# A change to a kernel

A Trainium2 kernel in raw Bass. Each change is traced through the code before it is run; then its result is given, and at the end why.

## The inputs

From the reference program:

~~~python
D_MODEL = 1024
BATCH = 1
SEQ = 512
DEPTH = 1
DEC_BATCH = 8
DEC_SEQ = 8
PAST_LEN = 2048
PAGE_SIZE = 128
CONV_DIM = 512
CONV_WIDTH = 31
N_HEADS = 8
QK_NOPE = 64
QK_ROPE = 32
QK_HEAD = QK_NOPE + QK_ROPE
V_HEAD = 64
Q_LORA = 384
KV_LORA = 256
ROPE_BASE = 10000.0
SCALE = QK_HEAD ** -0.5
Q_BLOCK = 128
D_FF = 2816
EPS = 1e-6
IN_SPLITS = (2 * CONV_DIM,
             2 * CONV_DIM + Q_LORA,
             2 * CONV_DIM + Q_LORA + KV_LORA,
             2 * CONV_DIM + Q_LORA + KV_LORA + QK_ROPE,
             2 * CONV_DIM + Q_LORA + KV_LORA + QK_ROPE + D_MODEL)
IN_COLS = 2 * CONV_DIM + Q_LORA + KV_LORA + QK_ROPE + 2 * D_MODEL
kernel_name = 'macaron_conv_mla_gated_hybrid_step'
~~~

The reference program's inputs, by name, type and shape:

~~~text
x_prompt: float32 [1, 512, 1024]
x_sample: float32 [8, 8, 1024]
cache_ckv: float32 [1, 160, 128, 256]
cache_kpe: float32 [1, 160, 128, 32]
state_conv: float32 [1, 8, 30, 512]
page_table: int32 [8, 16]
norm_ffn1: float32 [1, 1024]
ffn1_w_gu: float32 [1, 1024, 5632]
ffn1_w_down: float32 [1, 2816, 1024]
norm_mix: float32 [1, 1024]
w_in: float32 [1, 1024, 3744]
conv_w: float32 [1, 31, 512]
conv_b: float32 [1, 512]
conv_ln_g: float32 [1, 512]
conv_ln_b: float32 [1, 512]
w_conv_out: float32 [1, 512, 1024]
q_a_norm: float32 [1, 384]
w_uq: float32 [1, 384, 768]
kv_a_norm: float32 [1, 256]
w_uk: float32 [1, 256, 8, 64]
w_uv: float32 [1, 256, 8, 64]
q_head_norm: float32 [1, 96]
k_head_norm: float32 [1, 96]
w_attn_out: float32 [1, 512, 1024]
w_out: float32 [1, 1024, 1024]
norm_ffn2: float32 [1, 1024]
ffn2_w_gu: float32 [1, 1024, 5632]
ffn2_w_down: float32 [1, 2816, 1024]
~~~

## The kernel

This version passes the check below. Parts that the changes do not touch are left out, as marked.

~~~python
from contextlib import ExitStack
import numpy as np
import concourse.bass as bass
from concourse import mybir
F32 = mybir.dt.float32
F32R = mybir.dt.float32r
I32 = mybir.dt.int32
ALU = mybir.AluOpType
ACT = mybir.ActivationFunctionType
AX = mybir.AxisListType.X
ds = bass.ds
P = 128
D = 1024
KD = D // P
TP, NS, DS_ = 512, 8, 8
TS = NS * DS_
T = TP + TS
HALF = T // 2
PT_TILES = TP // P
# ... lines 20 to 27 left out
CT = C // P
W = 31
PRE = W - 1
H, DN, DR, DV = 8, 64, 32, 64
DH = DN + DR
QL, KL = 384, 256
LAT = QL + KL + DR
LATC = -(-LAT // P)
PAST, PAGE = 2048, 128
NP = PAST // PAGE
SCALE = float(DH) ** -0.5
# ... lines 39 to 42 left out
EXT = EXT_S + NS * SEG
HQ = H * DS_
# ... lines 45 to 48 left out
RAWS, HIS = 4, 2
# ... lines 50 to 73 left out
def layer(nc, x_t, cols_in, pages_t, pages_in, pages_k, state_conv, page_table, w, const, out):
    ctx = ExitStack()
    with ctx:
# ... lines 77 to 86 left out
        def sem(name):
            return ctx.enter_context(nc.semaphore(name))
# ... lines 89 to 173 left out
        s_buf = place("s_buf", [P, 2, NP + 1, HQ], F32, S2 + 4 * CT * EXT)
        cT_hi = place("cT_hi", [P, 2, 2 * KL], F32R, S2 + 22656)
        cT_lo = place("cT_lo", [P, 2, 2 * KL], F32R, S2 + 26752)
# ... lines 177 to 181 left out
        c_nat = place("c_nat", [P, 2, NP, KL + DR], F32, A0)
        assert 8 * NP * (KL + DR) <= S1 - A0
# ... lines 184 to 187 left out
        RING = 8
        c_ring = place("c_ring", [P, RING, KL], F32, S3)
        kpeT = place("kpeT", [P, 2, P], F32, rstd_at)
# ... lines 191 to 198 left out
        p_two = place("p_two", [P, NP + 1, 2, HQ], F32R, ring_at)
        PAGE_COLS = KL + 2
        HI_SLOT = 2080
        c_hi = [place(f"c_hi{j}", [P, 2, PAGE_COLS], F32R, at) for j, at in enumerate((
            ring_at + 4 * (NP + 1) * 2 * HQ, hi_at, hi_at + HI_SLOT, tb_at + 4 * NS * NP))]
        c_lo = place("c_lo", [P, 2, NP, KL + DR], F32R, A0)
# ... lines 205 to 228 left out
        def up_block(f, u):
            return early_rows if isinstance(u, int) and u == 0 else up_rows
# ... lines 231 to 237 left out
        def x_part(t):
            return next(i for i, (a, b) in enumerate(X_PARTS) if a <= t < b)
# ... lines 240 to 254 left out
        gate_in, up_in = [sem(f"gate_in{b}") for b in range(2)], sem("up_in")
        w7_sum, w7_hi, w7_lo, up2_lo, w7_used = (sem(n) for n in ("w7_sum", "w7_hi", "w7_lo", "up2_lo", "w7_used"))
        part_read, c_done, gate_act, plain_lo_done = (sem(n) for n in ("part_read", "c_done", "gate_act", "plain_lo_done"))
# ... lines 258 to 264 stand in the diff
        pool_step = sem("pool_step")
        ss_done, lat_inv, lat_root, lat_norm, kpe_done = (sem(n) for n in ("ss_done", "lat_inv", "lat_root", "lat_norm", "kpe_done"))
        q_roped, head_sq, head_red, q_gained, k_full, head_inv, head_root = (sem(n) for n in (
# ... lines 268 to 270 left out
        half_used, y_gated = sem("half_used"), sem("y_gated")
        masked, maxed, den_done = sem("masked"), sem("maxed"), sem("den_done")
# ... lines 273 to 280 stand in the diff
            return c_ring[:, at:at + 2, :].rearrange("p t c -> p (t c)")
        ct_hi, ct_lo = sem("ct_hi"), sem("ct_lo")
        page_mm, page_sq, page_red = (sem(n) for n in ("page_mm", "page_sq", "page_red"))
        pe_scored, scores_copied, scores_read = (sem(n) for n in ("pe_scored", "scores_copied", "scores_read"))
        q_hi_done, q_split = sem("q_hi_done"), sem("q_split")
        kpe_sq, kpe_red, kinv_done, kroot_done, new_copied, max_done, max_tr, diag_done, max_mm, shifted, p_done, p_summed, pages_used, lat_mm, lat_scaled, lat_tr, lat_read = (
            sem(n) for n in ("kpe_sq", "kpe_red", "kinv_done", "kroot_done", "new_copied", "max_done", "max_tr", "diag_done",
                             "max_mm", "shifted", "p_done", "p_summed", "pages_used", "lat_mm", "lat_scaled", "lat_tr", "lat_read"))
# ... lines 289 to 302 left out
        def stage(eng, h):
            for m, (dst, src) in enumerate(((q_head, q_nat), (k_head, k_nat))):
                inv = head_ss[:, m, 0:PT_TILES, ds(h, 1)].broadcast_to([P, PT_TILES, DH])
                ins = eng.tensor_tensor(dst[:, :, :], src[:, 0:PT_TILES, ds(h, 1), :].rearrange("p i h d -> p i (h d)"), inv, ALU.mult)
            ins.then_inc(staged, 1)
# ... lines 308 to 342 left out
        def of(u, m, c):
            return m * u + c if isinstance(u, int) else u[0] * (2 * m) + (m * u[1] + c)
        def set_uses(f, u, b, more):
            return 32 * (f * ((SEVEN[0] + 1 - b) // 2) + more) + (16 * (u - b) if isinstance(u, int) else u[0] * 32 + 16 * (u[1] - b))\
                if isinstance(u, int) else u[0] * 32 + (16 * (u[1] - b) + 32 * (f * ((SEVEN[0] + 1 - b) // 2) + more))
# ... lines 348 to 357 left out
        def load_chunk(sp, n, r, src, k0, k1, col, width, wait=True):
# ... lines 359 to 362 left out
            for a, b in ((k0, mid), (mid, k1)):
                sp.dma_start(dst[:, a - k0:b - k0, :], src[:, a:b, ds(col, width)]).then_inc(w_in_sem[r], 16)
        def arrived(n, r):
            return 32 * (n // RAWS + 1) if isinstance(n, int) else (n - r) * (32 // RAWS) + 32
# ... lines 367 to 371 left out
        def split_lo(pool, n, r, size):
            pool.wait_ge(w_hi_done, n + 1)
            for c in range(4):
                part = slice(c * size // 4, (c + 1) * size // 4)
                ins = pool.tensor_tensor(w_lobuf[:, r, part], w_rawbuf[:, r, part],
                                         w_hibuf[:, r % HIS, part].bitcast(F32), ALU.subtract)
            ins.then_inc(w_lo_done, 1)
        def half_product(pe, r, s, h, kts, hi, lo):
            for i, k in enumerate(kts):
# ... lines 381 to 383 left out
                for j, (a, b) in enumerate(((wh, hi), (wh, lo), (wl, hi))):
# ... lines 385 to 387 left out
        def product(pe, r, s, kts, hi, lo, width=P, w0=0, first=True, last=True, wait_k=None):
            for i, k in enumerate(kts):
# ... lines 390 to 394 left out
                for j, (a, b) in enumerate(((wh, hi), (wh, lo), (wl, hi))):
# ... lines 396 to 401 left out
        assert LAT - KEY_TILE * P == DR
        def key_parts(n):
            return w_hibuf[:, n % HIS, 0:2 * KD * DR].rearrange("p (k j c) -> p k j c", j=2, c=DR)
        def key_raw(n):
            return w_rawbuf[:, n % RAWS, 0:KD * DR].rearrange("p (k c) -> p k c", c=DR)
        def sequences(eng, seq):
            seq(0, 0, 1, False, True)
            with eng.Fori(0, NS // 2 - 2) as i:
# ... lines 410 to 412 left out
            seq(NS - 2, 0, NS // 2, True, True)
            seq(NS - 1, 1, NS // 2, True, False)
# ... lines 415 to 421 stand in the diff
            return not isinstance(s, int) or s <= STACKED
# ... lines 423 to 429 stand in the diff
            if stacked(r + 1):
# ... lines 431 to 436 stand in the diff
            return (s, t) if isinstance(s, int) else (None, t)
        def kpe_page(s, g):
# ... lines 439 to 450 left out
        def k_cols(b):
            return slice(SQ, KQ) if b == 0 else slice(0, KN)
        def s_cols(b):
            return slice(0, SQ) if b == 0 else slice(KN, KQ)
        def q_cols_of(b):
            return slice(0, SQ) if b == 0 else slice(SQ + KN, KQ + SQ)
        def queries(s):
            return q_lat[:, :, ds(s, 1), :, :].rearrange("p k s h q -> p k (s h q)")
        @block.sync
        def _(sp):
# ... lines 461 to 487 left out
            def load_seven(f, wv, u, b):
                col = of(u, P, PLAIN[f] * P)
                first = isinstance(u, int)
                for slot, k0 in ((GATE1, 0), (GATE2, KH)):
# ... lines 492 to 494 left out
                    sp.dma_start(dst, wv[:, k0:k0 + KH, ds(col, P)]).then_inc(gate_in[b], 16)
                if not first or u or f:
                    sp.wait_ge(up2_lo, unit_sums(f, u, 1, 0))
                for half, k0 in enumerate((0, KH)):
                    dst = up_block(f, u)[:, half, :].rearrange("p (k c) -> p k c", c=P)
                    sp.dma_start(dst, wv[:, k0:k0 + KH, ds(of(u, P, PLAIN[f] * P + DFF), P)]).then_inc(up_in, 16)
# ... lines 501 to 559 left out
            sp.dma_start(out["kpe_s"][0].rearrange("s t c -> (s t) c"), lat[0:TS, PT_TILES, QL + KL:LAT]).then_inc(stored, 16)
            sp.wait_ge(rows_done, 2 * NT)
            sp.dma_start(pages[:, :], page_table.rearrange("(a s) p -> a (s p)", a=1)).then_inc(state_in, 16)
# ... lines 563 to 613 stand in the diff
            sp.wait_ge(ct_lo, NS * PAIRS)
            sp.dma_start(w_uv[:, :, :], w["w_uv"][0].rearrange("(k p) h d -> p k (h d)", p=P)).then_inc(late_in, 16)
            sp.wait_ge(page_mm, NS * NP)
            sp.wait_ge(pe_scored, NS * (NP // 4))
# ... lines 618 to 636 left out
            for h in range(2):
                half = slice(h * HALF, (h + 1) * HALF)
                sp.wait_ge(x_done, 4 * KD + h)
                sp.dma_start(yv[:, KD - 1, half], xT[:, KD - 1, half]).then_inc(stored, 16)
            sp.wait_ge(stored, 16 * (CT + 5) + 16 * (KD + 1))
        @block.gpsimd
        def _(pool):
# ... lines 644 to 647 left out
            for n in range(2):
                pool.wait_ge(w_hi_done, n + 1)
                for c in range(4):
                    part = slice(c * KD * P // 4, (c + 1) * KD * P // 4)
                    pool.tensor_tensor(w_lobuf[:, n, part], w_rawbuf[:, n, part], w_hibuf[:, n, part].bitcast(F32), ALU.subtract)\
# ... lines 653 to 670 left out
            pool.tensor_tensor(key_parts(n)[:, :, 1, :], key_raw(n), key_parts(n)[:, :, 0, :].bitcast(F32), ALU.subtract).then_inc(w_lo_done, 1)
            pool.wait_ge(w_lo_done, n_gate)
            pool.tensor_tensor(add_parts[:, :], ident[0:2 * DR, 0:DR], ident[0:2 * DR, DR:2 * DR], ALU.add)
# ... lines 674 to 676 left out
            for c in range(4):
                part = slice(c * KD * P // 4, (c + 1) * KD * P // 4)
                ins = pool.tensor_tensor(w_lobuf[:, n_gate % RAWS, part], w_rawbuf[:, n_gate % RAWS, part],
                                         w_hibuf[:, n_gate % HIS, part].bitcast(F32), ALU.subtract).then_inc(w_piece, 1)
# ... lines 681 to 689 left out
            def link(ins):
                steps[0] += 1
                ins.then_inc(pool_step, 1)
# ... lines 693 to 700 left out
            pool.sem_inc(pages_used, EARLY_PAIRS)
            for i in range(NT):
# ... lines 703 to 705 left out
                pool.tensor_copy(k_nat[0:n, i, :, DN:DH], lat[0:n, i, None, QL + KL:LAT].broadcast_to([n, H, DR])).then_inc(k_full, 1)
# ... lines 707 to 730 left out
            pool.memset(s_buf[TS:P, :, NP, :], MASKED).then_inc(filled, 1)
            pool.wait_ge(filled, 5)
            for part in (p_two[TS:P, NP, :, :], new_hi[TS:P, :], new_lo[TS:P, :]):
# ... lines 734 to 741 left out
            pool.tensor_tensor(new_lo[0:TS, :], c_new[:, :], new_hi[0:TS, 0:KL].bitcast(F32), ALU.subtract).then_inc(filled, 1)
            pool.wait_ge(filled, 17)
            def split_pair(r, b, j):
                two = slice(2 * j, 2 * j + 2)
                pool.wait_ge(p_done, high_made(r, j))
# ... lines 747 to 771 stand in the diff
            for t in range(1, KD):
                n = n_merge + t
                split_lo(pool, n, n % RAWS, KD * P)
# ... lines 775 to 780 left out
        def _(act):
# ... lines 782 to 788 left out
            def x_parts(v, t, c, gain, x_hi=x_hi):
                act.wait_ge(x_done, t + (KD * v + 1))
                act.wait_ge(acc_done, t + (KD * v - 1))
                tile = xT[:, ds(t, 1), :]
                act.activation(sq[:, c % 2:c % 2 + 1, :], tile, ACT.Square).then_inc(sq_done, 1)
                act.activation(x_hi[:, ds(t, 1), :], tile, ACT.Copy, scale=cols[:, ds(t + gain, 1)]).then_inc(xh_done, 1)
# ... lines 795 to 805 left out
            def weight_hi(f, u, b, slot):
                if isinstance(u, int) and u == 1:
                    act.wait_ge(w_used, (n_ffn1_up, n_ffn2_up)[f] + 2 * PLAIN[f])
                elif not (isinstance(u, int) and u == 0):
# ... lines 810 to 820 left out
            def first_part(f, u):
                act.wait_ge(w7_used, unit_sums(f, u, 7, 1))
                if f or not (isinstance(u, int) and u == 0):
# ... lines 824 to 828 left out
            def seven(f, u, b, nxt):
                for slot in HI_ORDER[:2]:
                    weight_hi(f, nxt, 1 - b, slot)
                first_part(f, u)
                for slot in HI_ORDER[2:]:
                    weight_hi(f, nxt, 1 - b, slot)
# ... lines 835 to 943 left out
            def gate(g, q0=q_gate):
                act.wait_ge(unit_read, g + (q0 + 1))
                act.activation(gates[:, ds(g, 1), :], gates[:, ds(g, 1), :], ACT.Sigmoid).then_inc(sigmoid_done, 1)
# ... lines 947 to 955 left out
            def link(ins):
                steps[0] += 1
                ins.then_inc(act_step, 1)
# ... lines 959 to 974 left out
            for i in range(NT):
                n = P if i < PT_TILES else TS
                for m, src in enumerate((q_nat, k_nat)):
# ... lines 978 to 994 left out
            def pT_copy(h, g):
                b0, b1, bank = GROUPS[g]
                act.wait_ge(prob_tr, h * 3 + (g + 1))
                if g == 0 and not (isinstance(h, int) and h == 0):
# ... lines 999 to 1001 left out
            def exps(h, half):
                act.wait_ge(bias_done, h * 2 + (half + 1))
                for qi in (2 * half, 2 * half + 1):
                    act.activation(prob[:, qi, 0:(qi + 1) * P], score_tile(qi), ACT.Exp,
                                   bias=small[:, 1, qi:qi + 1], scale=SCALE, accum_out=small[:, 2, qi:qi + 1]).then_inc(exp_done, 1)
            def q_copy(h):
                act.wait_ge(head_tr, h + 1)
                if not (isinstance(h, int) and h == 0):
# ... lines 1010 to 1035 left out
            act.activation(w_ukT[:, :, :].rearrange("p h c -> p (h c)"), ps[0:DN, 2:6, :].rearrange("p b n -> p (b n)"), ACT.Copy).then_inc(ukT_done, 1)
            act.wait_ge(pv_done, H)
            act.activation(kq_hi[:, :, :, SQ:KQ], w_uk[:, :, :].rearrange("p k (g c) -> p k g c", g=2), ACT.Copy).then_inc(q_hi_done, 1)
# ... lines 1039 to 1045 stand in the diff
            act.wait_ge(prep_mm, 1)
            pages_hi(0, 0)
            act.activation(q_lat[:, 1].rearrange("p s h q -> p h s q"), ps[:, 4, :].rearrange("p (h s q) -> p h s q", h=H, s=NS), ACT.Copy).then_inc(prep_lat, 1)
            act.wait_ge(prep_lat, 2)
            queries_hi(0, 0)
            def soft_act(r, b):
                act.wait_ge(kinv_done, r + 1)
                act.activation(k_inv[:, :, :], k_inv[:, :, :], ACT.Sqrt).then_inc(kroot_done, 1)
                act.activation(s_buf[0:TS, b, NP, :], s_new[:, ds(r, 1), :, :].rearrange("p s h q -> p (s h q)"), ACT.Copy).then_inc(new_copied, 1)
                yield
                act.wait_ge(shifted, r + 1)
                for half in range(2):
                    t = slice(half * NP // 2, (half + 1) * NP // 2)
                    last = half == 1
                    if stacked(r + 1):
                        act.activation(p_two[:, t, 0, :], s_buf[:, b, t, :], ACT.Exp, scale=SCALE)
                        if last:
                            act.activation(p_two[0:TS, NP, 0, :], s_buf[0:TS, b, NP, :], ACT.Exp, scale=SCALE)
                    ins = act.activation(s_buf[:, b, t, :], s_buf[:, b, t, :], ACT.Exp, scale=SCALE)
                    if last:
                        ins = act.activation(s_buf[0:TS, b, NP, :], s_buf[0:TS, b, NP, :], ACT.Exp, scale=SCALE)
# ... lines 1067 to 1073 stand in the diff
                soft = soft_act(s - 1, 1 - b) if prev else None
                for pp in range(NP // 2):
                    if pp + 1 < NP // 2 or nxt:
                        pages_hi(s, pp + 1)
                    if pp == 4 and nxt:
                        queries_hi(s + 1, 1 - b)
                    for u in range(2):
# ... lines 1081 to 1083 left out
                        act.activation(s_buf[:, b, t, :].rearrange("p (g c) -> p g c", g=2), ps[:, n:n + 2, s_cols(b)], ACT.Copy).then_inc(scores_copied, 1)
# ... lines 1085 to 1087 left out
                        if not (isinstance(s, int) and s == 0 and t < 2):
                            act.wait_ge(page_red, s * NP + (t - 1))
                        act.activation(sq[:, u, 0:H * DN].rearrange("p (g c) -> p g c", g=2), ps[:, n:n + 2, k_cols(b)], ACT.Square).then_inc(page_sq, 1)
                        if prev and t in (1, 8, 9):
                            next(soft)
                        if prev and stacked(s):
                            if 2 <= t < 2 + EARLY_PAIRS:
                                pair_high(s - 1, 1 - b, t - 2, uses + (b - 1))
                            if t - LATE_AT in (0, 1):
                                for j in range(2):
                                    pair_high(s - 1, 1 - b, EARLY_PAIRS + 2 * (t - LATE_AT) + j, uses + (b - 1))
# ... lines 1099 to 1109 left out
                    if not nxt:
# ... lines 1111 to 1159 left out
        def _(pe):
# ... lines 1161 to 1371 left out
            def prob_transposes(h, g):
# ... lines 1373 to 1376 left out
                elif not (isinstance(h, int) and h == 0):
# ... lines 1378 to 1382 left out
            def values(h, bank=PV_BANK):
                if not (isinstance(h, int) and h == 0):
                    pe.wait_ge(o_done, h)
                for g, (b0, b1, _) in enumerate(GROUPS):
                    pe.wait_ge(probT_done, h * 3 + (g + 1))
                    for b in range(b0, b1):
                        i, k = blocks[b]
                        mm = pe.matmul(ps[:, bank, i * DV:(i + 1) * DV], probT[:, b, :], v_nat[:, k, ds(h * DV, DV)], start=k == 0, stop=k == i)
# ... lines 1391 to 1431 left out
            pe.transpose(ps[0:DR, 6, 0:TS], k_nat[0:TS, PT_TILES, 0, DN:DH], ident[0:TS, 0:TS]).then_inc(prep_tr, 1)
# ... lines 1433 to 1438 left out
            def new_scores():
# ... lines 1440 to 1443 left out
                pe.matmul(ps[0:TS, 7, :], kpeT_new[:, :], q_pe[0:DR, :, 0, :], start=False, stop=True)\
                    .then_inc(prep_mm, 1)
            def soft_pe(r, b):
# ... lines 1447 to 1449 left out
                yield
                pe.wait_ge(diag_done, r + 1)
# ... lines 1452 to 1457 stand in the diff
                            t = 2 * j + u
                            two = p_two[:, t].rearrange("p h n -> p (h n)")
                            pe.matmul(ps[:, 7, 0:PAGE_COLS], two, c_hi[j % EARLY_PAIRS][:, u, :], start=t == 0, stop=False)
                            mm = pe.matmul(ps[:, 7, 0:KL], two, page_lo(b, t), start=False, stop=False)
                        mm.then_inc(pages_used, 1)
                        if j < PAIRS - 1:
                            yield
                    two = p_two[:, NP].rearrange("p h n -> p (h n)")
                    pe.matmul(ps[:, 7, 0:KL], two, new_lo[:, :], start=False, stop=False)
                    pe.matmul(ps[:, 7, 0:PAGE_COLS], two, new_hi[:, :], start=False, stop=True).then_inc(lat_mm, 1)
# ... lines 1468 to 1478 left out
                pe.wait_ge(p_done, exp_made(r, 1))
                for t in range(NP):
                    mm = pe.matmul(ps[0:HQ, 7, 0:KL], s_buf[:, b, t, :], c_nat[:, b, t, 0:KL], start=t == 0, stop=False)
                    if t % 2:
                        mm.then_inc(pages_used, 1)
                pe.matmul(ps[0:HQ, 7, 0:KL], s_buf[0:TS, b, NP, :], c_new[:, :], start=False, stop=False)
                pe.wait_ge(p_summed, r + 1)
                pe.matmul(ps[0:HQ, 7, KL:KL + 1], den_sum[:, :], ones[:, 0:1], start=False, stop=False)
                pe.matmul(ps[0:HQ, 7, KL:KL + 1], s_buf[0:TS, b, NP, :], ones[0:TS, 0:1], start=False, stop=True).then_inc(lat_mm, 1)
# ... lines 1488 to 1494 left out
            def kpe_scores(s, g):
                pe.wait_ge(kpe_in[g % 2], (s * 2 + (g // 2 + 1)) * 64)
                if isinstance(s, int) and s == 0 and g == 0:
# ... lines 1498 to 1500 left out
                pe.matmul(ps[:, PEB, 0:4 * HQ], kpeT[:, g % 2, :], q_pe[:, ds(s, 1), :, :].rearrange("p s j n -> p (s j n)"), start=True, stop=True)\
                    .then_inc(pe_scored, 1)
            def pe_seq(s, b, uses, prev, nxt):
                soft = soft_pe(s - 1, 1 - b) if prev else None
                for pp in range(NP // 2):
                    g = pp // 2
                    if prev and not stacked(s) and pp in (6, 7):
# ... lines 1508 to 1510 left out
                    for u in range(2):
                        t = 2 * pp + u
                        if u == 0:
                            pe.wait_ge(ct_lo, s * (NP // 2) + (pp + 1))
                        if t == 0:
                            pe.wait_ge(q_hi_done, s + 2)
                        if not (isinstance(s, int) and s == 0 and t < 2):
# ... lines 1518 to 1522 left out
                        if prev and stacked(s):
                            for _ in range({12: 4, 15: 4}.get(t, 0)):
                                next(soft)
                        cols = slice(SQ * b, SQ * b + KQ)
                        for k in range(2):
                            c = (2 * u + k) * P
                            hi, lo = cT_hi[:, pp % 2, c:c + P], cT_lo[:, pp % 2, c:c + P]
                            if prev and k == 1 and t in ((7, 8, 15) if stacked(s) else (7, 8)):
# ... lines 1531 to 1562 left out
            pe.wait_ge(ct_lo, NS * NP // 2)
# ... lines 1564 to 1600 left out
        def _(dve):
            dve.sem_inc(x_done, KD)
            dve.sem_inc(unit_read, 4)
            def x_low(v, t, c, gain, hi, lo):
                dve.wait_ge(xh_done, t + (KD * v + 1))
                dve.scalar_tensor_tensor(lo[:, ds(t, 1), :], xT[:, ds(t, 1), :], cols[:, ds(t + gain, 1)],
                                         hi[:, ds(t, 1), :].bitcast(F32), op0=ALU.mult, op1=ALU.subtract).then_inc(xl_done, 1)
# ... lines 1608 to 1619 left out
            def weight_sums(f, u, b):
# ... lines 1621 to 1629 left out
                dve.tensor_tensor(raw[:, DIF, 1, :], raw[:, GATE1, 1, :], rows[:, 0, :], ALU.subtract).then_inc(w7_sum, 1)
                dve.wait_ge(w7_sum, unit_sums(f, u, 4, 1))
                dve.tensor_tensor(raw[:, SUM_G, 1, :], raw[:, SUM_U, 1, :], raw[:, GATE1, 1, :], ALU.subtract).then_inc(w7_sum, 1)
            def last_weight_sum(f, u, b):
                raw = w7_raw[b]
                dve.wait_ge(w7_sum, unit_sums(f, u, 4, 3))
                dve.tensor_tensor(raw[:, REST, 1, :], raw[:, GATE2, 1, :], raw[:, SUM_G, 1, :], ALU.subtract).then_inc(w7_sum, 1)
            def weight_low(f, u, b, slot):
                dve.wait_ge(w7_sum, unit_sums(f, u, 4, 3 if slot == GATE1 else 4))
                dve.wait_ge(w7_hi, unit_sums(f, u, 7, HI_ORDER.index(slot) + 1))
                dve.tensor_tensor(w7[b][:, slot, 1, :], w7_raw[b][:, slot, 1, :], w7[b][:, slot, 0, :].bitcast(F32), ALU.subtract).then_inc(w7_lo, 1)
            def up2_low(f, u, b):
                dve.wait_ge(w7_sum, unit_sums(f, u, 4, 1))
                dve.wait_ge(w7_hi, unit_sums(f, u, 7, HI_ORDER.index(UP2) + 1))
                dve.tensor_tensor(w7[b][:, UP2, 1, :], up_block(f, u)[:, 1, :], w7[b][:, UP2, 0, :].bitcast(F32), ALU.subtract).then_inc(up2_lo, 1)
            dve.wait_ge(rows_in, 2 * 16)
            for t in range(KD):
                dve.wait_ge(xh_done, t + 1)
                dve.scalar_tensor_tensor(x2_lo[:, t, :], xT[:, t, :], cols[:, G_FFN1 + t:G_FFN1 + t + 1], x2_hi[:, t, :].bitcast(F32),
                                         op0=ALU.mult, op1=ALU.subtract).then_inc(xl_done, 1)
# ... lines 1650 to 1690 left out
            def tokens_sum(f, i):
# ... lines 1692 to 1695 left out
                dve.tensor_tensor(xs_raw[:, out, 1], xs_raw[:, x, 1], xs_raw[:, z, 1], ALU.subtract).then_inc(xs_sum, 1)
            def tokens_low(f, blk):
                dve.wait_ge(xs_sum, 4 * f + 4)
                dve.wait_ge(xs_hi, 7 * f + {GATE1: 1, GATE2: 2, REST: 3, DIF: 4, SUM_U: 5, SUM_G: 6, UP2: 7}[blk])
                dve.tensor_tensor(xs[:, blk, 1], xs_raw[:, blk, 1], xs[:, blk, 0].bitcast(F32), ALU.subtract).then_inc(xs_lo, 1)
# ... lines 1701 to 1723 left out
            def hidden(f, u):
# ... lines 1725 to 1728 left out
                dve.tensor_tensor(a[:, ds(t, 1), :], ta[:, None, :], tb[:, None, :], ALU.mult).then_inc(a_made, 1)
# ... lines 1730 to 1761 left out
            def hidden_low(f, t):
                dve.wait_ge(ah_done, FT * f + t + 1)
                dve.tensor_tensor(a_lo[:, t, :], a[:, t, :], a_hi[:, t, :].bitcast(F32), ALU.subtract).then_inc(al_done, 1)
            def plain_low(n0, n):
                r = (n0 + n) % RAWS
                dve.wait_ge(w_hi_done, n0 + n + 1)
                dve.tensor_tensor(w_lobuf[:, r, 0:KD * P], w_rawbuf[:, r, 0:KD * P], w_hibuf[:, r % HIS, 0:KD * P].bitcast(F32), ALU.subtract)                    .then_inc(plain_lo_done, 1)
# ... lines 1769 to 1822 left out
            def tap(ct, k, done):
# ... lines 1824 to 1826 left out
                if done is None:
                    dve.tensor_scalar(dst, src, cw, cols[:, ds(ct + G_CB, 1)], ALU.mult, ALU.add).then_inc(conv_p_step, 1)
# ... lines 1829 to 1891 left out
            def link(ins):
                steps[0] += 1
                ins.then_inc(dve_step, 1)
# ... lines 1895 to 1963 left out
            def k_copy(h):
                dve.wait_ge(head_tr, h + 1)
                if not (isinstance(h, int) and h == 0):
# ... lines 1967 to 1974 left out
            def bias(h, half):
                two = slice(2 * half, 2 * half + 2)
                dve.wait_ge(maxed, h * PT_TILES + 2 * half + 2)
                dve.tensor_scalar(small[:, 1, two], small[:, 0, two], -SCALE, None, ALU.mult).then_inc(bias_done, 1)
# ... lines 1979 to 1990 left out
            def inverse_sums(h):
                dve.wait_ge(exp_done, h * PT_TILES + PT_TILES)
                if not (isinstance(h, int) and h == 0):
                    dve.wait_ge(o_done, h)
                dve.reciprocal(den_inv[:, :], small[:, 2, :]).then_inc(den_done, 1)
            def outputs(h, bank=PV_BANK):
                dve.wait_ge(pv_done, h + 1)
                dve.wait_ge(den_done, h + 1)
                dst = o_nat[:, 0:PT_TILES, ds(h * DV, DV)]
# ... lines 2000 to 2023 left out
            dve.tensor_copy(rope_rep[:, :, :, :], q_new[:, :, None, DN:DH].broadcast_to([TS, H, 4, DR])).then_inc(prep_q, 1)
# ... lines 2025 to 2032 left out
            def rope_queries(j):
                rows = slice(j * DR, (j + 1) * DR)
                return dve.tensor_copy(q_pe[rows, :, j, :].rearrange("p s (h q) -> p h s q", q=DS_),
                                       ps[rows, 7, :].rearrange("p (h s q) -> p h s q", h=H, s=NS))
            dve.wait_ge(q_hi_done, 1)
            for k in range(2):
# ... lines 2039 to 2047 stand in the diff
                rope_queries(j)
            dve.wait_ge(prep_tr, 4)
            dve.tensor_copy(kpeT_new[:, :], ps[0:DR, 6, 0:TS]).then_inc(prep_copied, 1)
            dve.wait_ge(prep_mm, 1)
            dve.tensor_copy(q_lat[:, 0].rearrange("p s h q -> p h s q"), ps[:, 2, :].rearrange("p (h s q) -> p h s q", h=H, s=NS)).then_inc(prep_lat, 1)
            def queries_lo(s, b):
                dve.wait_ge(q_hi_done, s + 2)
                for k in range(2):
# ... lines 2056 to 2062 stand in the diff
                dve.wait_ge(prep_mm, 2)
                new = s_new[:, :, :, :]
                link(dve.tensor_tensor(new, ps[0:TS, 7, :].rearrange("p (s h q) -> p s h q", h=H, q=DS_),
                                       head_ss[0:TS, 1, PT_TILES, None, :, None].broadcast_to([TS, NS, H, DS_]), ALU.mult))
                dve.tensor_tensor(new, new, new_mask[:, :, None, :].broadcast_to([TS, NS, H, DS_]), ALU.add).then_inc(ready_new, 1)
            def soft_dve(r, b):
                def own(ins, k):
                    ins.then_inc(soft_step, 1)
                    dve.wait_ge(soft_step, r * SOFT + k)
                dve.wait_ge(kpe_sq, r + 1)
                dve.tensor_reduce(kpe_ss[:, :], c_nat[:, b, :, KL:KL + DR], AX, ALU.add).then_inc(kpe_red, 1)
# ... lines 2074 to 2081 left out
                sv = s_buf[:, b, 0:NP, :].rearrange("p t (h q) -> p (t h) q", q=DS_)
# ... lines 2083 to 2087 left out
                dve.tensor_reduce(mx[:, :], s_buf[:, b, :, :].rearrange("p t n -> p n t"), AX, ALU.max).then_inc(max_done, 1)
# ... lines 2089 to 2095 left out
                dve.tensor_tensor(s_buf[:, b, 0:NP, :], s_buf[:, b, 0:NP, :], m.broadcast_to([P, NP, HQ]), ALU.subtract)
                dve.tensor_tensor(s_buf[0:TS, b, NP, :], s_buf[0:TS, b, NP, :], ps[0:TS, 7, 0:HQ], ALU.subtract).then_inc(shifted, 1)
                yield
                if stacked(r + 1):
# ... lines 2100 to 2105 left out
                else:
                    dve.wait_ge(p_done, exp_made(r, 1))
                    dve.tensor_reduce(den_sum[:, :], s_buf[:, b, 0:NP, :].rearrange("p t n -> p n t"), AX, ALU.add).then_inc(p_summed, 1)
# ... lines 2109 to 2114 left out
                for k in range(2):
                    ins = dve.tensor_copy(o_all[k][:, :, ds(r, 1), :].rearrange("p h s q -> p h (s q)"),
                                          ps[:, 7, k * HQ:(k + 1) * HQ].rearrange("p (h q) -> p h q", h=H))
                    if k == 0 and not stacked(r + 1):
                        ins.then_inc(soft_step, 1)
                ins.then_inc(lat_read, 1)
# ... lines 2121 to 2130 left out
            def ln_centre(c):
                dve.wait_ge(ln_mean, 3)
                dve.tensor_tensor(y[:, c, :], y[:, c, :], ln_stat[:, :], ALU.subtract).then_inc(ln_centred, 1)
# ... lines 2134 to 2148 left out
                dve.tensor_tensor(y[:, c, :], y[:, c, :], ln_stat[:, :], ALU.mult).then_inc(ln_done, 1)
            def y_low(c):
                dve.wait_ge(yh_done, c + 1)
# ... lines 2152 to 2163 stand in the diff
                        queries_lo(s + 1, 1 - b)
                    if isinstance(s, int) and s == 0:
                        if pp == 3:
# ... lines 2167 to 2171 left out
                    elif not isinstance(s, int):
                        for _ in range((0, 0, 0, 1, 1, 2, 2, 0)[pp]):
                            late_tap(s * PER + (EARLY - PER + next(taps)))
                    if prev and not stacked(s) and pp in (6, 7):
# ... lines 2176 to 2188 left out
                    if not nxt and pp in (1, 2, 4, 5):
                        ln_scale((1, 2, 4, 5).index(pp))
                    if not nxt and pp == 7:
# ... lines 2192 to 2194 left out
                    for u in range(2):
# ... lines 2196 to 2198 left out
                        if prev and stacked(s) and t == NP - 2:
                            next(soft)
                    if pp % 2:
                        g = pp // 2
                        dve.wait_ge(pe_scored, s * 4 + (g + 1))
                        dve.wait_ge(scores_copied, s * NP + 4 * (g + 1))
                        sv = s_buf[:, b, 4 * g:4 * g + 4, :]
                        dve.tensor_tensor(sv, ps[:, PEB, 0:4 * HQ].rearrange("p (t n) -> p t n", t=4), sv, ALU.add).then_inc(scores_read, 1)
                    if prev and stacked(s) and pp == 7:
# ... lines 2208 to 2237 left out
            for c in range(CT):
# ... lines 2239 to 2241 left out
                dve.tensor_tensor(oT_lo[:, c, TP:T], ps[:, 2 * s + 1, 0:TS], oT_hi[:, c, TP:T].bitcast(F32), ALU.subtract).then_inc(unit_read, 1)
            for t in range(KD):
# ... lines 2244 to 2252 left out
                dve.tensor_tensor(m_lo[:, t, :], ta[:, :], m_hi[:, t, :].bitcast(F32), ALU.subtract).then_inc(ml_done, 1)
# ... lines 2254 to 2268 left out
            for h in range(2):
                dve.wait_ge(w_used, n_ffn2_down + 2 * KD + h)
                half = xT[:, KD - 1, h * HALF:(h + 1) * HALF]
                dve.scalar_tensor_tensor(half, unit((KD - 1) % 4)[:, h], 0.5, half, op0=ALU.mult, op1=ALU.add).then_inc(x_done, 1)
# ... lines 2273 to 2280 left out
def laid_out(inputs):
# ... lines 2282 to 2285 left out
    pages_t = ckv.transpose(0, 2, 1).reshape(-1, KL // P, P, PAGE).transpose(0, 2, 1, 3).reshape(-1, P, KL)
# ... lines 2287 to 2307 left out
~~~

## The check

Each version is built for the chip and then run in the instruction-level simulator with its race detector on. The run must end, and the outputs must be finite and agree with the reference within bounds. A version can fail by a data race, a semaphore race, a deadlock, NaN or inf, wrong values, a read of memory that it has not written, or a refusal by the build. The simulator fills memory that was never written with NaN and refuses most reads of bytes that still belong to an earlier tile.

## Change 1, to the kernel above

~~~diff
--- before.py
+++ after.py
@@ -258,7 +258,7 @@
         sigmoid_done = sem("sigmoid_done")
         conv_p_step, conv_s_step = sem("conv_p_step"), sem("conv_s_step")
         small_in, late_in = sem("small_in"), sem("late_in")
-        split_made = sem("split_made")
+        split_made, p_low = sem("split_made"), sem("p_low")
         filled = sem("filled")
         dve_step = sem("dve_step")
         act_step = sem("act_step")
@@ -273,8 +273,8 @@
         prep_q, prep_tr, prep_copied, prep_mm, prep_lat, ready_new, uk_split = (sem(n) for n in (
             "prep_q", "prep_tr", "prep_copied", "prep_mm", "prep_lat", "ready_new", "uk_split"))
         ukT_done = sem("ukT_done")
-        nat_in = [[sem(f"nat_in{b}{g}") for g in range(NP // 4)] for b in range(2)]
-        ring_in = [sem(f"ring_in{g}") for g in range(2)]
+        nat_in = [sem(f"nat_in{b}") for b in range(2)]
+        ring_in = [sem(f"ring_in{j}") for j in range(RING // 2)]
         kpe_in = [sem(f"kpe_in{g}") for g in range(2)]
         def ring_pair(pp):
             at = (2 * pp + RING // 2) % RING
@@ -415,7 +415,7 @@
         STACKED = NS - 2
         SOFT = 6
         PAIRS, EARLY_PAIRS = NP // 2, len(c_hi)
-        SPLITS = PAIRS + 2
+        SPLITS = PAIRS
         HIGHS = PAIRS + 2
         LATE_AT = 11
         def stacked(s):
@@ -423,7 +423,7 @@
         def page_lo(b, t):
             return c_lo[:, b, t, 0:KL]
         def pair_made(r, j):
-            return r * SPLITS + (EARLY_PAIRS + 1 if j < EARLY_PAIRS else j + 3)
+            return r * SPLITS + (j + 1)
         def high_made(r, j):
             return r * HIGHS + (j + 1 if j < EARLY_PAIRS else j + 3)
         def exp_made(r, half):
@@ -431,6 +431,9 @@
                 return r * HIGHS + (EARLY_PAIRS + 1 + half)
             return STACKED * HIGHS + (r - STACKED) * 2 + (1 + half)
         PEB = 6
+        def pages_lo(eng, s, pp):
+            eng.wait_ge(ct_hi, s * PAIRS + (pp + 1))
+            eng.tensor_tensor(cT_lo[:, pp % 2, :], ring_pair(pp), cT_hi[:, pp % 2, :].bitcast(F32), ALU.subtract).then_inc(ct_lo, 1)
         LN_MEAN, LN_VAR = (NS - 3, 8), (NS - 2, 10)
         THIRD = T // 3
         def at(s, t):
@@ -563,51 +566,69 @@
             sp.wait_ge(state_in, 16 * (CT + 1))
             def page_of(s, t):
                 return sp.value_load(pages[0:1, ds(s * NP + t, 1)], min_val=0, max_val=pages_t.shape[0] - 1)
-            def load_ring(g, found):
-                for u, page in enumerate(found):
-                    sp.dma_start(c_ring[:, (4 * g + u + RING // 2) % RING, :], pages_t[ds(page, 1), :, :].rearrange("a p c -> (a p) c"))\
-                        .then_inc(ring_in[g % 2], 16)
-            def load_rows(b, g, found):
-                for u, page in enumerate(found):
-                    sp.dma_start(c_nat[:, b, 4 * g + u, :], pages_in[ds(page, 1), :, :].rearrange("a p c -> (a p) c")).then_inc(nat_in[b][g], 16)
-            def load_kpe(g, found):
-                for u, page in enumerate(found):
-                    sp.dma_start(kpeT[u * DR:(u + 1) * DR, g % 2, :], pages_k[ds(page, 1), :, :].rearrange("a d t -> (a d) t")).then_inc(kpe_in[g % 2], 16)
-            def load_pages(s, b, used=None):
-                for g in range(NP // 4):
-                    found = [page_of(s, 4 * g + u) for u in range(4)]
-                    sp.wait_ge(ct_lo, s * PAIRS + (2 * g - 2))
-                    load_ring(g, found)
+            def found(s, t0, n):
+                return [page_of(s, t0 + u) for u in range(n)]
+            def load_ring(pp, two):
+                for u, page in enumerate(two):
+                    sp.dma_start(c_ring[:, (2 * pp + u + RING // 2) % RING, :], pages_t[ds(page, 1), :, :].rearrange("a p c -> (a p) c"))\
+                        .then_inc(ring_in[pp % (RING // 2)], 16)
+            def load_rows(b, pp, two):
+                for u, page in enumerate(two):
+                    sp.dma_start(c_nat[:, b, 2 * pp + u, :], pages_in[ds(page, 1), :, :].rearrange("a p c -> (a p) c")).then_inc(nat_in[b], 16)
+            def load_kpe(s, g):
+                four = found(s, 4 * g, 4)
+                if not (isinstance(s, int) and s == 0 and g < 2):
                     sp.wait_ge(pe_scored, s * (NP // 4) + (g - 1))
-                    load_kpe(g, found)
+                for u, page in enumerate(four):
+                    sp.dma_start(kpeT[u * DR:(u + 1) * DR, g % 2, :], pages_k[ds(page, 1), :, :].rearrange("a d t -> (a d) t"))\
+                        .then_inc(kpe_in[g % 2], 16)
+            def load_pair(s, b, pp, used=None):
+                two = found(s, 2 * pp, 2)
+                sp.wait_ge(ct_lo, s * PAIRS + (pp - 3))
+                load_ring(pp, two)
+                if pp >= PAIRS // 2:
+                    q = pp - PAIRS // 2
+                    two = found(s, 2 * q, 2)
                     if used is not None:
-                        sp.wait_ge(pages_used, used + 2 * (g + 1))
-                    load_rows(b, g, found)
+                        sp.wait_ge(pages_used, used + (q + 1))
+                    load_rows(b, q, two)
+                elif used is not None:
+                    q = pp + PAIRS // 2
+                    two = found(s - 1, 2 * q, 2)
+                    sp.wait_ge(pages_used, used + (q + 1 - PAIRS))
+                    load_rows(1 - b, q, two)
+                if pp % 2:
+                    load_kpe(s - 1 if pp == 1 else s, 3 if pp == 1 else (pp - 3) // 2)
             sp.wait_ge(rows_done, 2 * NT + PT_TILES)
-            found = [page_of(0, u) for u in range(4)]
-            load_ring(0, found)
-            load_kpe(0, found)
+            for pp in range(2):
+                load_ring(pp, found(0, 2 * pp, 2))
+            load_kpe(0, 0)
             sp.wait_ge(prep_q, 1)
-            load_rows(0, 0, found)
-            for g in (1, 2):
-                load_rows(0, g, [page_of(0, 4 * g + u) for u in range(4)])
+            for pp in range(6):
+                load_rows(0, pp, found(0, 2 * pp, 2))
             sp.wait_ge(prep_tr, 2)
             sp.wait_ge(uk_split, 1)
-            found = [page_of(0, 4 + u) for u in range(4)]
-            load_ring(1, found)
-            load_kpe(1, found)
-            load_rows(0, 3, [page_of(0, 12 + u) for u in range(4)])
-            for g in (2, 3):
-                found = [page_of(0, 4 * g + u) for u in range(4)]
-                sp.wait_ge(ct_lo, 2 * g - 2)
-                load_ring(g, found)
-                sp.wait_ge(pe_scored, g - 1)
-                load_kpe(g, found)
+            for pp in range(2, 4):
+                load_ring(pp, found(0, 2 * pp, 2))
+            load_kpe(0, 1)
+            for pp in range(6, PAIRS):
+                load_rows(0, pp, found(0, 2 * pp, 2))
+            for pp in range(4, PAIRS):
+                two = found(0, 2 * pp, 2)
+                sp.wait_ge(ct_lo, pp - 3)
+                load_ring(pp, two)
+            load_kpe(0, 2)
             sp.wait_ge(prep_mm, 2)
-            load_pages(1, 1)
+            for pp in range(PAIRS):
+                load_pair(1, 1, pp)
             with sp.Fori(1, NS // 2) as i:
                 for b in range(2):
-                    load_pages(i * 2 + b, b, i * (2 * PAIRS) + (EARLY_PAIRS + PAIRS * (b - 2)))
+                    for pp in range(PAIRS):
+                        load_pair(i * 2 + b, b, pp, i * (2 * PAIRS) + (EARLY_PAIRS + PAIRS * (b - 2)))
+            for q in range(PAIRS // 2, PAIRS):
+                sp.wait_ge(pages_used, EARLY_PAIRS + PAIRS * (NS - 3) + (q + 1))
+                load_rows(1, q, found(NS - 1, 2 * q, 2))
+            load_kpe(NS - 1, 3)
             sp.wait_ge(lat_mm, STACKED)
             for t in range(2):
                 load_merge(t)
@@ -747,25 +768,21 @@
                 pool.tensor_tensor(c_lo[:, b, two, 0:KL], c_nat[:, b, two, 0:KL],
                                    c_hi[j % EARLY_PAIRS][:, :, 0:KL].bitcast(F32), ALU.subtract)\
                     .then_inc(split_made, 1)
-            def probabilities_low(r, b, half):
-                t = slice(half * NP // 2, (half + 1) * NP // 2)
-                pool.wait_ge(p_done, exp_made(r, half))
-                ins = pool.tensor_tensor(p_two[:, t, 1, :], s_buf[:, b, t, :], p_two[:, t, 0, :].bitcast(F32), ALU.subtract)
-                if half:
-                    ins = pool.tensor_tensor(p_two[0:TS, NP, 1, :], s_buf[0:TS, b, NP, :], p_two[0:TS, NP, 0, :].bitcast(F32), ALU.subtract)
-                ins.then_inc(split_made, 1)
             def squares(s, b, uses, prev, nxt):
-                if prev and stacked(s):
-                    for j in range(EARLY_PAIRS):
-                        split_pair(s - 1, 1 - b, j)
-                    for half in range(2):
-                        probabilities_low(s - 1, 1 - b, half)
-                    for j in range(EARLY_PAIRS, PAIRS):
-                        split_pair(s - 1, 1 - b, j)
+                later = not (isinstance(s, int) and s == 0)
+                for pp in range(PAIRS):
+                    if later and pp < PAIRS - 1:
+                        pages_lo(pool, s, pp + 1)
+                    if prev and stacked(s):
+                        for j in ((), (), (0, 1), (2, 3), (), (), (4, 5), (6, 7))[pp]:
+                            split_pair(s - 1, 1 - b, j)
+                if not later:
+                    pool.wait_ge(ct_lo, PAIRS)
+                if nxt:
+                    pages_lo(pool, s, PAIRS)
                 if not nxt:
                     split_lo(pool, n_merge, n_merge % RAWS, KD * P)
-                for g in range(NP // 4):
-                    pool.wait_ge(nat_in[b][g], uses * 64)
+                pool.wait_ge(nat_in[b], uses * (16 * NP))
                 k = c_nat[:, b, :, KL:KL + DR]
                 pool.tensor_tensor(k, k, k, ALU.mult).then_inc(kpe_sq, 1)
             sequences(pool, squares)
@@ -1039,7 +1056,7 @@
             def queries_hi(s, b):
                 act.activation(kq_hi[:, :, :, q_cols_of(b)], queries(s).rearrange("p k (g c) -> p k g c", g=2), ACT.Copy).then_inc(q_hi_done, 1)
             def pages_hi(s, pp):
-                act.wait_ge(ring_in[pp // 2 % 2], (s * 2 + (pp // 4 + 1)) * 64)
+                act.wait_ge(ring_in[pp % (RING // 2)], (s * 2 + (pp // 4 + 1)) * 32)
                 if not (isinstance(s, int) and s == 0 and pp < 2):
                     act.wait_ge(page_mm, s * NP + (2 * pp - 2))
                 act.activation(cT_hi[:, pp % 2, :], ring_pair(pp), ACT.Copy).then_inc(ct_hi, 1)
@@ -1067,7 +1084,7 @@
                     ins.then_inc(p_done, 1)
                     yield
             def pair_high(r, b, j, uses):
-                act.wait_ge(nat_in[b][j // 2], uses * 64)
+                act.wait_ge(nat_in[b], uses * (16 * NP))
                 act.wait_ge(pages_used, r * PAIRS + (j + 1))
                 act.activation(c_hi[j % EARLY_PAIRS][:, :, 0:KL], c_nat[:, b, 2 * j:2 * j + 2, 0:KL], ACT.Copy).then_inc(p_done, 1)
             def act_seq(s, b, uses, prev, nxt):
@@ -1452,6 +1469,7 @@
                 pe.matmul(ps[:, 7, 0:HQ], ones[0:HQ, :], diag[:, :], start=True, stop=True).then_inc(max_mm, 1)
                 yield
                 if stacked(r + 1):
+                    pe.wait_ge(p_low, r + 1)
                     for j in range(PAIRS):
                         pe.wait_ge(split_made, pair_made(r, j))
                         for u in range(2):
@@ -2039,9 +2057,6 @@
                 uk = w_uk[:, k].rearrange("p (g c) -> p g c", g=2)
                 ins = dve.tensor_tensor(kq_lo[k][:, :, SQ:KQ], uk, kq_hi[:, k, :, SQ:KQ].bitcast(F32), ALU.subtract)
             ins.then_inc(uk_split, 1)
-            def pages_lo(s, pp):
-                dve.wait_ge(ct_hi, s * PAIRS + (pp + 1))
-                dve.tensor_tensor(cT_lo[:, pp % 2, :], ring_pair(pp), cT_hi[:, pp % 2, :].bitcast(F32), ALU.subtract).then_inc(ct_lo, 1)
             dve.wait_ge(prep_tr, 3)
             dve.wait_ge(filled, 4)
             for j in range(3):
@@ -2056,7 +2071,7 @@
                     q = q_lat[:, k, ds(s, 1), :, :].rearrange("p s (g h) q -> p g (s h q)", g=2)
                     ins = dve.tensor_tensor(kq_lo[k][:, :, q_cols_of(b)], q, kq_hi[:, k, :, q_cols_of(b)].bitcast(F32), ALU.subtract)
                 ins.then_inc(q_split, 1)
-            pages_lo(0, 0)
+            pages_lo(dve, 0, 0)
             dve.wait_ge(prep_lat, 2)
             queries_lo(0, 0)
             def new_scores():
@@ -2152,12 +2167,20 @@
                 dve.tensor_tensor(y_lo[:, c, :], y[:, c, :], y_hi[:, c, :].bitcast(F32), ALU.subtract).then_inc(yl_done, 1)
             def late_tap(k):
                 tap(CT - 1, k, k + AT_LOOP if not isinstance(k, int) or k else None)
+            def probabilities_low(r, b):
+                for half in range(2):
+                    t = slice(half * NP // 2, (half + 1) * NP // 2)
+                    dve.wait_ge(p_done, exp_made(r, half))
+                    dve.tensor_tensor(p_two[:, t, 1, :], s_buf[:, b, t, :], p_two[:, t, 0, :].bitcast(F32), ALU.subtract)
+                dve.tensor_tensor(p_two[0:TS, NP, 1, :], s_buf[0:TS, b, NP, :], p_two[0:TS, NP, 0, :].bitcast(F32), ALU.subtract).then_inc(p_low, 1)
             def dve_seq(s, b, uses, prev, nxt):
                 soft = soft_dve(s - 1, 1 - b) if prev else None
                 taps = iter(range(PER))
                 for pp in range(NP // 2):
-                    if pp + 1 < NP // 2 or nxt:
-                        pages_lo(s, pp + 1)
+                    if isinstance(s, int) and s == 0 and pp + 1 < PAIRS:
+                        pages_lo(dve, s, pp + 1)
+                    if prev and stacked(s) and pp == 5:
+                        probabilities_low(s - 1, 1 - b)
                     if prev and pp < (5 if stacked(s) else 6):
                         next(soft)
                     if pp == 4 and nxt:
~~~

### Trace

1. Hunks, in order.
- Semaphore `p_low` is added.
- `nat_in` becomes one semaphore per buffer. `ring_in` becomes four, one per ring pair.
- `SPLITS` falls to 8 and `pair_made` becomes `r*8+j+1`.
- `pages_lo` takes an engine and touches `c_ring`, `cT_hi`, `cT_lo`, `ct_hi` and `ct_lo`.
- SP loads by pairs. Rows 8..15 of a sequence move into the next sequence's loads, and `kpeT` group 3 moves too.
- Pool gains `pages_lo` and loses `probabilities_low`.
- ACT waits for 32 per ring load and 256 per `nat_in` use.
- PE waits for `p_low`. DVE keeps `pages_lo` only for s=0 and gains `probabilities_low` at pp=5.

2. Ring. `load_ring` fills slots `(2*pp+u+4)%8`, and `ring_pair` starts at `(2*pp+4)%8`. Pair 0 uses 4,5; pair 2 uses 0,1; pair 7 uses 2,3. Each of the four semaphores gets 32 per load and two loads per sequence, so `(s*2+(pp//4+1))*32` gives 32 at (0,0), 64 at (0,4), and 96 at (0,8), which is pair (1,0). Is a slot overwritten early? Pair pp waits for `ct_lo >= s*8+pp-3`, the low split of the pair four earlier. That split waited for `ct_hi`, so both readers have finished. The same chain puts ACT's previous `ring_in` wait before the new increments.

3. `ct_lo` now has two producers. DVE makes 1 before the loop and 2..8 during s=0. Pool runs `pool.wait_ge(ct_lo, PAIRS)` before making 9, so the producers are ordered. For s=1..6 Pool makes pairs 1..7 and then the next sequence's pair 0; s=7 makes seven. The total is 8+1+48+7 = 64, matching `NS*PAIRS`. No value can come from either engine by chance.

4. `cT_lo` reuse: does Pool overwrite a half that PE still reads? Pool waits for `ct_hi` of pair pp, and ACT had waited for `page_mm >= s*16+2*pp-2`, which covers pair pp-2. ACT's overwrite of `cT_hi` is ordered after Pool's read through PE's `ct_lo` wait and that `page_mm`. All operands are SBUF with equal partitions, so Pool may take them.

5. Rows and `pages_used`. With s=2i+b, `used` is 8(s-2)+4. At pp=4..7, buffer b's rows for pair q wait for 8(s-2)+4+q+1, which is sequence s-2's pair q consumed. At pp=0..3, pair q=4..7 of s-1 waits for 8(s-3)+4+q+1, again the old tenant. For s=2 the second form gives 1..4, met by Pool's initial 4, and buffer 1 had no earlier page tenant. s=0 loads all eight pairs at the start; s=1 loads 0..3 itself and 4..7 in s=2. The tail loads s=7's 4..7 with last wait 4+40+8 = 52, exactly r=0..5 consumed. Each use therefore has sixteen DMAs, 256 increments.

6. A shared `nat_in`: can a later use help an earlier wait? The Trainium skill (DMA: Bandwidth & Descriptors) says that two in-flight DMAs on one semaphore make partial counts unsafe. Here every wait is for the whole 256 multiple. The next use begins at (s+2,4), after `ct_lo >= 8(s+2)+1`. That value follows ACT's `pages_hi(s+1,8)` at pp=7, later than its last `pair_high` wait at t=12. Pool's own wait is earlier in Pool's order. No increment crosses a pending wait.

7. Does late row loading close a cycle? Pool ends s by waiting for 256, with rows up to q=7 issued at (s+1,3). That needs `ct_lo >= 8(s+1)`; Pool has already made 8(s+1)+1. Before it, SP meets `load_kpe(s,3)` at (s+1,1), needing `pe_scored >= 4s+2`, an earlier score group. The rows of (s+1,3) precede `load_kpe(s+1,0)`. So Pool is released, `kpe_sq` rises, and DVE's soft step at pp=0 can go on.

8. `kpeT`. The order is g=0,1 at the start, 2 before s=1, then 3 at (1,1); in general g=0 at (s,3), 1 at (s,5), 2 at (s,7), 3 at (s+1,1). The needed `ct_lo` values are 8s, 8s+2, 8s+4 and 8s+6, the low splits of pairs before PE's pp=0,2,4,6. The slot waits are 4s+g-1, the tenant two groups back. Group (0,3) now sits behind `prep_mm >= 2`. DVE takes that value for new scores in s=0, seemingly at pp=3; PE's place for it is left out. DVE's later reductions feed PE before group 3 is used, so PE must have done it by then.

9. A middle stacked trip, s=3, r=2. ACT makes highs j=0..3 at t=2..5 and exponentials at t=8,9. Pool runs lows (3,1),(3,2),(3,3), splits 0,1, low 4, splits 2,3, lows 5,6,7, splits 4,5, then 6,7, then low 8. PE at t=12 needs `ct_lo` 31, made at Pool pp=5, plus `p_low` 3 and `split_made` 17..20. Splits 0..3 are made. DVE passes shift by pp=4 and waits at pp=5 for `exp_made(2,1)` = 26, from ACT t=9. ACT at t=9 needs only page reductions through t=7, done in DVE pp=3. ACT at t=11,12 waits for `pages_used` 21..24, which PE supplies at t=12. Splits 4..7 then follow, and PE takes them at t=15. Pool's low 7 precedes split 4, so PE reaches t=14. No circle appears.

10. `probabilities_low` moved engines. Its p_done waits are 25 and 26 at r=2, both halves plus the NP rows. `p_low` rises on the last DVE instruction; the Trainium skill (TensorE: Matmul & The Clock Gate) gives VectorE a strict FIFO queue, and the earlier writes need no separate increment here. Can ACT overwrite `s_buf` while DVE reads it? PE waits for `p_low` before pair 0, and ACT's t=12 high waits for `pages_used` 24, so the next tenant of that buffer follows DVE's read. The next overwrite of `p_two` comes after DVE's next `shifted`. The unused rows TS..P at NP remain as Pool filled them.

11. Waits removed with DVE's `pages_lo`: does `queries_lo` lose protection against PE? It waits for `q_hi_done >= s+2`; ACT produced that after `pages_hi(s,5)` waited for `page_mm >= 16s+8`, so readers of sequence s-1 are finished. PSUM bank 6's reuse wait in `kpe_scores` is left out and cannot be checked. Bank 7's max step waits through left-out lines.

12. At s=7 Pool does seven lows, then `split_lo(n_merge)`. SP reaches the merge load after `pe_scored >= 30` and `lat_mm >= 6`, both attainable before g=3. r=6 and r=7 use the unsplit branch and never ask for `p_low` or `split_made`. The last `p_low` wait is 6, for r=5.

13. Weighing: counts, slots and trips agree, and no fault was found. The riskiest new access is the late row DMA into `c_nat`, counted on one semaphore; it is closed by `sp.wait_ge(pages_used, used + (q + 1 - PAIRS))` and the full wait `uses * (16 * NP)`. What remains is an ordering in left-out lines that had leaned on DVE making `ct_lo`. The forecast is a pass.

Verdict before the run: it passes the check (chance of passing: 80 in 100).

### Result

The version passed the check. It also gave the right result on a Trainium2 chip.

## Why change 1 passed

A near version failed with a semaphore race:

~~~text
SemaphoreRace: Pool (I-4268) increments semaphore 202:ct_lo from 9 to 10 and is not ordered after PE (I-10292)'s wait for it >= 9, which can be met by DVE (I-15728) (incremented it to 9) and also by this update: on hardware the wait may pass after either.
~~~

From that version to this one:

~~~diff
--- before.py
+++ after.py
@@ -777,5 +777,7 @@
                         for j in ((), (), (0, 1), (2, 3), (), (), (4, 5), (6, 7))[pp]:
                             split_pair(s - 1, 1 - b, j)
-                if later and nxt:
+                if not later:
+                    pool.wait_ge(ct_lo, PAIRS)
+                if nxt:
                     pages_lo(pool, s, PAIRS)
                 if not nxt:
@@ -2176,5 +2178,5 @@
                 taps = iter(range(PER))
                 for pp in range(NP // 2):
-                    if isinstance(s, int) and s == 0:
+                    if isinstance(s, int) and s == 0 and pp + 1 < PAIRS:
                         pages_lo(dve, s, pp + 1)
                     if prev and stacked(s) and pp == 5:
~~~

The easiest place to break is the handover of `ct_lo` from DVE to Pool. In the near version DVE ran `pages_lo(dve, s, pp + 1)` for every pp of s=0, so with its first split it made counts 1 to 9. Pool made its first at s=1, pair 1, count 10. That split waits only for `ct_hi`. ACT's matching `page_mm` wait is 16, the last pair of s=0, and says nothing about DVE's ninth split. The two increments could change places, and PE's wait for 9 could pass on Pool's. The message names exactly this.

Now `pp + 1 < PAIRS` stops DVE at 8, and Pool makes 9 behind `pool.wait_ge(ct_lo, PAIRS)`. Pool's 9 therefore follows all of DVE's increments, and 9 and 10 come from one engine in order. The count stays 8+1+48+7 = 64, which matches `NS*PAIRS`. The rule, an increment that a wait did not count but that could meet it in a counted one's place must be ordered after that wait or after the increments it counted, fits the message.

The regrouped row loads hold too. Each use of a `c_nat` buffer brings 16 DMAs of 16, and every wait is for a multiple of 256. The DMA page says that only full counts show landed data. The next use starts only after ACT's last wait on the old one.

The trace in hindsight. The forecast was right. Step 3 decided it: it finds two producers and closes them with `pool.wait_ge(ct_lo, PAIRS)`, the line the near version lacked. Step 13 ranks the row DMA as riskiest, though step 3's handover is where the near version broke.

Step 11 is false in "It waits for `q_hi_done >= s+2`; ACT produced that after `pages_hi(s,5)`": the call there is `queries_lo(s + 1, 1 - b)`, which waits for s+3. Its conclusion survives.

Steps 8 and 11 rest on left-out lines for the place of `prep_mm` and for the waits on banks 6 and 7. The pass settles in the simulator step 8's fear of a circle and step 11's fear of a lost order; the chip run shows only a right result.

To carry over. When the increments of one counting semaphore move partly to another engine, find the last increment of the old engine and the first of the new, and check that the new one is ordered after the old one, or else after every consumer's wait that it could meet in the old one's place.
